# A change to a kernel

A Trainium2 kernel in raw Bass. Each change is traced through the code before it is run; then its result is given, and at the end why.

## The inputs

From the reference program:

~~~python
D_MODEL = 1024
BATCH = 1
SEQ = 256
DEPTH = 2
BLOCK = 128
EPS = 1e-6
NEG = -1e30
MLA_HEADS = 8
MLA_Q_RANK = 256
MLA_KV_RANK = 128
MLA_NOPE = 64
MLA_ROPE = 32
MLA_V = 64
MLA_WIDTH = MLA_HEADS * MLA_V
ROPE_THETA = 10000.0
SWA_HEADS = 8
SWA_KV_HEADS = 2
SWA_GROUP = SWA_HEADS // SWA_KV_HEADS
SWA_HEAD_DIM = 64
SWA_WINDOW = 128
SWA_WIDTH = SWA_HEADS * SWA_HEAD_DIM
SWA_KV_WIDTH = SWA_KV_HEADS * SWA_HEAD_DIM
DIFF_HEADS = 4
DIFF_HEAD_DIM = 64
DIFF_WIDTH = DIFF_HEADS * 2 * DIFF_HEAD_DIM
REL_BUCKETS = 32
REL_MAX_DIST = 128
REL_HEADS = SWA_HEADS + DIFF_HEADS
N_BRANCH = 3
IN_SPLITS = (MLA_Q_RANK, MLA_KV_RANK, MLA_ROPE, MLA_WIDTH,
             SWA_WIDTH, SWA_KV_WIDTH, SWA_KV_WIDTH, SWA_WIDTH,
             DIFF_WIDTH, DIFF_WIDTH, DIFF_WIDTH, DIFF_WIDTH,
             N_BRANCH * D_MODEL)
IN_COLS = sum(IN_SPLITS)
DEPTH_2 = 1
GRID_W = 64
CTX_LEN = 256
NA_HEAD_DIM = 64
N_NA_HEADS = (D_MODEL // 2) // NA_HEAD_DIM
NA_WIN_H = 8
NA_WIN_W = 16
def setup_inputs(seed=0):
    out = dict(first_inputs(seed))
    for name, value in second_inputs(seed + 1).items():
        if name != "x":
            out[name + "_2"] = value
    return out
def setup_inputs(seed=0):
    import zlib
    import numpy as np
    out = dict(_drawn_inputs(seed))
    spreads = {}
    factors = {'g_q': 2.696, 'sink': 8.0, 'g_post2_2': 4.34, 'na_rpb_2': 7.704}
    for name, (base, spread) in spreads.items():
        noise = np.random.default_rng([zlib.crc32(name.encode()), seed]).standard_normal(out[name].shape)
        drawn = base * np.exp(spread * noise) if base else spread * noise
        out[name] = jnp.asarray(drawn.astype(out[name].dtype))
    for name, factor in factors.items():
        out[name] = (out[name] * factor).astype(out[name].dtype)
    return out
~~~

## The kernel

This version passes the check below. Parts that the changes do not touch are left out, as marked.

~~~python
from contextlib import ExitStack
import math
import numpy as np
import concourse.bass as bass
from concourse import mybir
ALU = mybir.AluOpType
ACT = mybir.ActivationFunctionType
F32 = mybir.dt.float32
U32 = mybir.dt.uint32
AX_X = mybir.AxisListType.X
P = 128
D = 1024
S = 256
KT = D // P
TT = S // P
LAYERS = 2
EPS = 1e-6
NEG = -1e30
SPLIT = dict(cq=256, ckv=128, kr=32, za=512, qb=512, kb=128, vb=128, zb=512, qc=512, kc=512, vc=512, zc=512, g=3 * D)
COL, _o = {}, 0
for _k, _n in SPLIT.items():
    COL[_k] = _o
    _o += _n
IN_COLS = _o
MLA_H, NOPE, ROPE, VD = 8, 64, 32, 64
QK = NOPE + ROPE
BAND = 3 * P
REL = 512
SLOT = 4 * 512
RING = 6
MRING = 13
def layer_loads():
    loads = []
    def chunk(name, rows, c0, w):
        for r in range(0, rows, 512):
# ... lines 36 to 48 stand in the diff
        chunk("w_in", D, COL[z], 512)
    for c in range(6):
        chunk("w_in", D, COL["g"] + 512 * c, 512)
        if c < 4:
            chunk("mods_next", D, 512 * c, 512)
    for w in ("w_o_swa", "w_o_diff", "w_o_mla"):
        for c in range(2):
            loads.append((w, 0, 4, 512 * c, 512))
    for c in range(2):
        chunk("w_out", D, 512 * c, 512)
    return loads
LOADS = layer_loads()
NLOAD = len(LOADS)
assert NLOAD % RING == 0
def layer_jobs():
    jobs = []
    for i in range(4):
        jobs.append(("xT", i, ()))
    i = 0
# ... lines 68 to 82 stand in the diff
    for g in range(6):
        jobs += [("g", 2 * g, (i, i + 1)), ("g", 2 * g + 1, (i, i + 1))]
        i += 2
        if g < 4:
            jobs.append(("ada", g, (i, i + 1)))
            i += 2
        if 1 <= g < 5:
            jobs.append(("modT", g - 1, ()))
    for b in range(3):
        for j in range(4):
            jobs.append(("wo", 4 * b + j, (i + j // 2,)))
        i += 2
    for t in range(2):
        jobs += [("wout", 2 * t + c, (i + 2 * c, i + 2 * c + 1)) for c in range(2)]
    i += 4
    assert i == NLOAD
    return jobs
JOBS = layer_jobs()
NJOB = len(JOBS)
BANKS = 3
assert NJOB % BANKS == 0, NJOB
FIRST_FILL = next(n for n, j in enumerate(JOBS) if j[0] == "z")
FIRST_WO = next(n for n, j in enumerate(JOBS) if j[0] == "wo")
JOB_OF = {}
for _n, _j in enumerate(JOBS):
    JOB_OF[_j[0], _j[1]] = _n
MIDDLE = JOBS[JOB_OF["rotk", 0]:FIRST_FILL]
GATE_LOADS = {i: 1 + (r > 0) for i, (name, r, _, _, _) in enumerate(LOADS) if name == "mods_now"}
# ... lines 111 to 126 left out
def share(jobs, first, last, parts, t):
    pieces = []
    for j in range(first, last):
        cost = {"ada": 1 / 3, "mod": 1 / 3, "modT": 1 / 10, "modT2": 1 / 10}.get(jobs[j][0])
# ... lines 131 to 134 left out
    for (j, quarters, _), p in zip(pieces, part):
        if p == t:
            mine[j] = mine.get(j, ()) + quarters
# ... lines 138 to 145 left out
    kind, h, _ = UNITS[u]
# ... lines 147 to 213 left out
for _set in range(2):
# ... lines 215 to 218 left out
    NCONST.append(_o)
# ... lines 220 to 226 left out
def na_onehot():
    qc, kc = np.arange(64)[:, None], np.arange(64)[None, :]
    dc = np.clip(kc - qc + 15, 0, 30)
    w0 = np.clip(qc - 8, 0, 48)
    out = np.zeros((32, 64, 64), np.float32)
    inside = (kc >= w0) & (kc < w0 + 16)
    out[np.where(inside, dc, 0), qc, kc] = inside
# ... lines 234 to 240 left out
VV, _o = {}, 0
for _k, _n in dict(c=8, c2=8, cc2=8, gpre1=8, gpre2=8, bsh1=8, bsc1=8, bsh2=8, bsc2=8, lbl=8, hgn=128).items():
    VV[_k] = (_o, _o + _n)
    _o += _n
NVV = _o
class Signal:
    def __init__(self, sem, per=0, base=0):
        self.sem, self.per, self.base, self.l, self.n = sem, per, base, 0, 0
    def enter(self, l):
        self.l, self.n = l, 0
    def at(self, l, k):
        assert not isinstance(l, int) or l * self.per + k + self.base > 0, "a wait that has nothing to wait for"
        assert isinstance(l, int) or k + self.base > 0, "a wait that may be against zero"
        return l * self.per + k + self.base
    def up(self):
        self.n += 1
        return 1
    def last(self):
        return self.at(self.l, self.n)
NA_H, HG_H, CH = 8, 4, 32
NCHUNK = 2 * S // CH
IN2 = {k: 512 * i for i, k in enumerate(("qn", "kn", "vn", "qh", "zf", "zb", "ih", "gh"))}
ORDER2 = ("kn", "vn", "qn", "qh", "zf", "zb", "gh", "ih")
MODS_AFTER = {"ih": (0, 1, 2, 3)}
def second_loads():
    loads = []
# ... lines 267 to 283 stand in the diff
    return loads
LOADS2 = second_loads()
OWN_GATE = {i: 1 + (r > 0) for i, (name, r, _, _, _) in enumerate(LOADS2) if name == "mods_now"}
LAST_GATE = {i: 1 + (r > 0) for i, (name, r, _, c0, _) in enumerate(LOADS2) if name == "w_mods" and c0 >= 2 * D}
SCAN_MODS = ((("mod", 0), ("mod", 1)), (("modT2", 0), ("mod", 2), ("modT2", 1), ("mod", 3)),
             (("modT2", 2), ("modT2", 3)), (("gate3", 0), ("gate3", 1)))
def second_jobs():
    jobs = [("cT", i, ()) for i in range(4)]
    i, n = {}, 0
# ... lines 293 to 312 stand in the diff
    jobs += [("gh", n, i["gh"]) for n in range(2)]
    jobs += [("ih", n, i["ih"]) for n in range(4)]
    for d in range(2):
        jobs += [("A", 2 * d + t, ()) for t in range(2)]
    jobs += [("kkT", d, ()) for d in range(2)]
    for h in range(HG_H):
        jobs.append(("kvc", h, ()))
        jobs += [("kv", 2 * h + d, ()) for d in range(2)]
        if h + 1 < HG_H:
            jobs += [("kkT", 2 * (h + 1) + d, ()) for d in range(2)]
        jobs += [(k, n, i[n] if k == "mod" else ()) for k, n in SCAN_MODS[h]]
    jobs += [("oT", n, ()) for n in range(2)]
    for c in range(2):
        jobs += [("wo2", 2 * c + t, (out_load + 2 * c, out_load + 2 * c + 1)) for t in range(2)]
    jobs += [("xT3", i, ()) for i in range(4)]
    return jobs
JOBS2 = second_jobs()
JOB2 = {(j[0], j[1]): n for n, j in enumerate(JOBS2)}
LAST2 = {i: n for n, j in enumerate(JOBS2) for i in j[2]}
FILL2, AFTER_FILL2 = JOB2["tqh", 0], JOB2["ih", 0]
UNITS2 = 2 * NA_H
TICKS2 = UNITS2 + 1
def unit2(t):
    return 2 * (t // 4) + t % 2, t // 2 % 2
def fill2_shares(t):
# ... lines 338 to 348 left out
def expert_loads():
    loads, used, n = [], [], 0
    for e in range(NE):
        for kt in range(8):
            n += kt < 7
            for kind in ("gate", "up"):
                loads.append((e, kind, kt))
                used.append(n if kt < 7 else n + 1)
        for i in range(11):
            loads.append((e, "down", i))
            n += i % 2 == 0 and i < 10
            used.append(n if i < 10 else n + 1)
    return loads, used
def slots_full(loads):
    total, full = [0] * MRING, []
    for n, (_, kind, i) in enumerate(loads):
        total[n % MRING] += 32 if (kind, i) == ("down", 10) else 16
        full.append(total[n % MRING])
# ... lines 367 to 370 left out
def blocks_kernel(nc, A, out):
    scr_t5 = nc.dram_tensor("t5_rows", (12, 32, REL), F32, kind="Internal").ap()
    scr_na = nc.dram_tensor("na_rows", (120, 4096), F32, kind="Internal").ap()
    with ExitStack() as ctx:
        arena = ctx.enter_context(nc.sbuf_tensor("arena", [P, 53200], F32))
# ... lines 376 to 385 left out
        ring = take(RING * SLOT).rearrange("p (s n) -> p s n", s=RING)
# ... lines 387 to 395 left out
        G1 = take(D)
# ... lines 397 to 405 left out
        vc = take(2 * 512)
# ... lines 407 to 417 left out
        mrow = take(2 * 512)
# ... lines 419 to 436 left out
        vbv, vcv, vmv = view(vb, 2, P), view(vc, 2, 512), view(vm, 2, 512)
# ... lines 438 to 460 left out
        row2_b, row2_g = arena[:, b2 + 1024:b2 + 2048], arena[:, b2 + 2048:b2 + 3072]
# ... lines 462 to 469 left out
        ring_full = [sem(f"ring_full{i}") for i in range(RING)]
# ... lines 471 to 481 left out
        cx_in, row_in, cst2_in = sem("context_in"), sem("gate_rows_in"), sem("tables_2_in")
# ... lines 483 to 531 left out
        def gate_rows(dve, loads, half, turns, cond, acc):
            both = [i for i, n in sorted(loads.items()) if n == half]
            for i in both:
                dve.wait_ge(ring_full[(MOD_LOADS + i) % RING], 16 * (turns + (MOD_LOADS + i) // RING + 1))
            for k in range(4):
                for c, i in enumerate(both):
                    a, w = acc[:, 512 * c:512 * c + 512], ring[:, (MOD_LOADS + i) % RING, 512 * k:512 * k + 512]
                    kt = 4 * (half - 1) + k
                    if kt == 0:
                        ins = nc.vector.tensor_scalar(a, w, cav[:, kt, cond:cond + 1], None, ALU.mult)
                    else:
                        if kt == 4:
                            dve.wait_ge(gate_read.sem, gate_read.at(0, gate_read.n - 1 + c))
                        else:
                            dve.wait_ge(gate_own.sem, gate_own.at(0, gate_own.n - 1 + (c if kt in (3, 7) else 0)))
                        ins = nc.vector.scalar_tensor_tensor(a, w, cav[:, kt, cond:cond + 1], a, ALU.mult, ALU.add)
                    if kt == 7:
                        ins.then_inc(gate_sum.sem, gate_sum.up())
                    elif kt == 3:
                        ins.then_inc(gate_read.sem, gate_read.up())
                    else:
                        ins.then_inc(gate_own.sem, gate_own.up())
        def partial_rows(b):
            return b.rearrange("p (a k c) -> p a c k", a=4, k=4)[:, :, 0:3, :]
        def dram(name, l, r, k, c0, w):
            if name in ("mods_now", "mods_next"):
                name, l = "w_mods", l + (name == "mods_next")
# ... lines 559 to 561 left out
        def _(sp):
# ... lines 563 to 565 left out
            for i in range(MOD_LOADS):
                if i >= RING:
                    sp.wait_ge(job_done.sem, made(0, FIRST_MODS.index(("ada", (i - RING) // 2)) - PRE))
                s_ = i % RING
                src = A["w_mods"][0, 512 * (i % 2):512 * (i % 2) + 512, 512 * (i // 2):512 * (i // 2) + 512]
                sp.dma_start(view(ring[:, s_, :], 4, 512), src.rearrange("(k p) c -> p k c", p=P)).then_inc(ring_full[s_], 16)
            for l in range(LAYERS):
                for i, (name, r, k, c0, w) in enumerate(LOADS):
                    if i - RING in GATE_LOADS:
                        half_read = gate_read if GATE_LOADS[i - RING] == 1 else gate_sum
                        sp.wait_ge(half_read.sem, half_read.at(l, 2))
                    elif i >= RING:
                        sp.wait_ge(job_done.sem, made(l, LAST_USER[i - RING]))
                    elif l > 0:
                        sp.wait_ge(job_done.sem, made(l - 1, LAST_USER[i - RING + NLOAD]))
                    else:
                        sp.wait_ge(job_done.sem, made(0, FIRST_MODS.index(("ada", (MOD_LOADS + i - RING) // 2)) - PRE))
                    s_ = (MOD_LOADS + i) % RING
                    sp.dma_start(view(ring[:, s_, 0:k * w], k, w), dram(name, l, r, k, c0, w)).then_inc(ring_full[s_], 16)
        @block.tensor
        def _(pe):
# ... lines 587 to 593 left out
            for j, (kind, c) in enumerate(FIRST_MODS, -PRE):
                b = bank[j % BANKS]
                pe.wait_ge(reader(j), free(0, j))
                if kind == "ada":
                    for h in range(2):
                        i = 2 * c + h
                        pe.wait_ge(ring_full[i % RING], 16 * (i // RING + 1))
                        for k in range(4):
                            mm = pe.matmul(b[32 * k:32 * k + 32, :], cav[:, 4 * h + k, :], ring[:, i % RING, 512 * k:512 * k + 512],
                                           start=h == 0, stop=h == 1)
                else:
                    rows_job = FIRST_MODS.index(("ada", c)) - PRE
                    pe.wait_ge(reader(rows_job), taken(0, rows_job))
                    for i in range(4):
                        mm = pe.transpose(b[:, i * P:i * P + P], mrow[:, 512 * (c % 2) + i * P:512 * (c % 2) + i * P + P], ident)
# ... lines 609 to 612 left out
            for l in range(LAYERS):
                enter("pe", l)
                waited = set()
                def slot(i):
                    if i not in waited:
                        waited.add(i)
                        pe.wait_ge(ring_full[(MOD_LOADS + i) % RING], 16 * (l * (NLOAD // RING) + (MOD_LOADS + i) // RING + 1))
                    _, _, k, _, w = LOADS[i]
                    return view(ring[:, (MOD_LOADS + i) % RING, 0:k * w], k, w)
# ... lines 622 to 632 left out
                def job(j, quarters=WHOLE):
# ... lines 634 to 642 left out
                    elif kind == "modT":
                        pe.wait_ge(reader(JOB_OF["ada", n]), taken(l, JOB_OF["ada", n]))
                        for i in range(4):
                            c = 512 * (n % 2) + i * P
                            mm = pe.transpose(b[:, i * P:i * P + P], mrow[:, c:c + P], ident)
                    elif kind == "gate":
                        pe.wait_ge(gate_sum.sem, gate_sum.at(l, n + 1))
                        mm = pe.matmul(b, C("ones"), mrow[:, 512 * n:512 * n + 512], start=True, stop=True)
# ... lines 651 to 664 left out
                    elif kind in ("qb", "qc", "kc"):
# ... lines 666 to 673 left out
                    elif kind == "vc":
# ... lines 675 to 689 left out
                    elif kind == "rotq":
# ... lines 691 to 693 left out
                    elif kind == "kn":
# ... lines 695 to 827 left out
        def _(act):
# ... lines 829 to 834 left out
            for j, (kind, c) in enumerate(FIRST_MODS, -PRE):
                if kind == "ada":
                    act.wait_ge(job_done.sem, made(0, j))
                    nc.scalar.copy(mrow[:, 512 * (c % 2):512 * (c % 2) + 512], bank[j % BANKS]).then_inc(reader(j), 1)
# ... lines 839 to 844 left out
            for l in range(LAYERS):
# ... lines 846 to 884 left out
                for kind, n, _ in MIDDLE:
                    j = JOB_OF[kind, n]
                    b = bank[j % BANKS]
                    if kind == "qc":
                        copy_job(j, qcT[:, 512 * n:512 * n + 512], b)
                    elif kind == "vc":
# ... lines 891 to 893 left out
                    elif kind == "kn":
# ... lines 895 to 911 left out
                for t in range(TICKS):
# ... lines 913 to 922 left out
                    for j in fill_jobs(t):
# ... lines 924 to 931 left out
                        elif kind == "ada":
                            nc.scalar.copy(mrow[:, 512 * (n % 2):512 * (n % 2) + 512], bank[j % BANKS]).then_inc(reader(j), 1)
# ... lines 934 to 948 left out
                else:
# ... lines 950 to 952 left out
                    act.dma_start(row2_b, A["b_mod_2"][:, 2 * D:3 * D].to_broadcast([P, D])).then_inc(row_in, 16)
                    act.dma_start(row2_g, A["g_post1_2"].to_broadcast([P, D])).then_inc(row_in, 16)
# ... lines 955 to 1008 left out
        def _(dve):
# ... lines 1010 to 1035 left out
            for l in range(LAYERS):
                enter("dve", l)
                dve.wait_ge(lv_in, 16 * l + 16)
                if l == 0:
                    for c in range(4):
                        j = FIRST_MODS.index(("modT", c)) - PRE
                        dve.wait_ge(reader(j), taken(0, j))
                    nc.vector.tensor_tensor(AB[:, 0:16], mcv[:, 0:16, 0], lv[:, LV["bsh"][0]:LV["bsc"][1]], ALU.add).then_inc(ab_own.sem, ab_own.up())
                    dve.wait_ge(ab_own.sem, ab_own.last())
                    nc.vector.scalar_tensor_tensor(AB[:, 8:16], AB[:, 8:16], 1.0, L("gpre"), ALU.add, ALU.mult).then_inc(ab_ready.sem, ab_ready.up())
                dve.wait_ge(ab_ready.sem, ab_ready.at(l, 1))
                for t in range(2):
                    j = JOB_OF["xT", 2 * t + 1]
                    dve.wait_ge(job_done.sem, made(l, j))
                    for i in range(4):
                        ins = nc.vector.tensor_scalar(hTv[:, 4 + i, t * P:t * P + P], bank[j % BANKS][:, i * P:i * P + P],
                                                      AB[:, 12 + i:13 + i], AB[:, 4 + i:5 + i], ALU.mult, ALU.add)
                    ins.then_inc(reader(j), 1)
                if l == 0:
                    dve.wait_ge(pro_pe.sem, pro_pe.at(0, 1))
                    nc.vector.tensor_copy(T5S[0:12, :], MB[0:12, :]).then_inc(pro_v.sem, pro_v.up())
                    for g in range(4):
                        dve.wait_ge(pro_pe.sem, pro_pe.at(0, 2 + g))
                        nc.vector.tensor_copy(EN[0:120, 1024 * g:1024 * g + 512], (*SB, TB, OB)[g][0:120, :]).then_inc(pro_v.sem, pro_v.up())
                ll = L("lam").rearrange("p (a b c) -> p a b c", a=2, b=2)
# ... lines 1061 to 1067 stand in the diff
                nc.vector.tensor_scalar(lam[:, 4:5], lam[:, 4:5], L("laminit", 0, 1), None, ALU.subtract).then_inc(v_own.sem, v_own.up())
                dve.wait_ge(v_own.sem, v_own.last())
                nc.vector.tensor_scalar(lam[:, 5:6], L("gsub"), L("laminit", 1, 1), None, ALU.mult).then_inc(v_own.sem, v_own.up())
                dve.wait_ge(v_own.sem, v_own.last())
                dve.wait_ge(misc_done.sem, misc_done.at(l, 1))
                nc.vector.tensor_scalar(ms4, MB[:, 0:4], EPS, None, ALU.add).then_inc(ms_ready.sem, ms_ready.up())
                def columns(n):
# ... lines 1075 to 1081 stand in the diff
                nc.vector.scalar_tensor_tensor(ckv, ckv, L("gkv"), MB[:, S:2 * S], ALU.mult, ALU.mult).then_inc(misc_read.sem, misc_read.up())
                j = JOB_OF["kb", 0]
                dve.wait_ge(job_done.sem, made(l, j))
                nc.vector.tensor_copy(kbv[:, 0, :], bank[j % BANKS][:, 0:S]).then_inc(kb_ready.sem, kb_ready.up())
                dve.wait_ge(kb_swapped.sem, kb_swapped.at(l, 1))
                nc.vector.tensor_copy(kbv[:, 1, :], bank[j % BANKS][:, S:2 * S]).then_inc(reader(j), 1)
                R = slice(NOPE, QK)
                cos, sin = C("cos32")[R], C("sin32")[R]
                j = JOB_OF["rotk", 0]
                dve.wait_ge(job_done.sem, made(l, j))
                nc.vector.tensor_tensor(th[R, 0:S], bank[j % BANKS][R, 0:S], sin, ALU.mult).then_inc(v_own.sem, v_own.up())
                dve.wait_ge(v_own.sem, v_own.last())
                nc.vector.tensor_tensor(th[R, 512:512 + S], kav[R, 0, :], cos, ALU.mult).then_inc(v_own.sem, v_own.up())
                dve.wait_ge(v_own.sem, v_own.last())
# ... lines 1096 to 1101 stand in the diff
                        continue
                    j = JOB_OF[kind, n]
                    dve.wait_ge(job_done.sem, made(l, j))
                    if kind == "gate":
                        a = slice(512 * n, 512 * n + 512)
                        nc.vector.tensor_tensor(row_b[:, a], bank[j % BANKS], row_b[:, a], ALU.add).then_inc(v_own.sem, v_own.up())
                        dve.wait_ge(v_own.sem, v_own.last())
                        nc.vector.scalar_tensor_tensor(G1[:, a], row_b[:, a], 0.5, row_g[:, a], ALU.mult, ALU.mult).then_inc(reader(j), 1)
                        continue
                    if kind == "kc":
                        nc.vector.tensor_copy(kcT[:, 512 * n:512 * n + 512], bank[j % BANKS]).then_inc(reader(j), 1)
                        continue
                    two = lambda a: a.unsqueeze(1).to_broadcast([ROPE, 2, S])
                    q_ = qav[R, 2 * n:2 * n + 2, :]
                    tmp = view(th[:, 0:512], 2, S)[R]
                    nc.vector.tensor_tensor(tmp, view(bank[j % BANKS], 2, S)[R], two(sin), ALU.mult).then_inc(v_own.sem, v_own.up())
                    dve.wait_ge(v_own.sem, v_own.last())
                    nc.vector.tensor_tensor(q_, q_, two(cos), ALU.mult).then_inc(v_own.sem, v_own.up())
# ... lines 1120 to 1125 stand in the diff
                    b = view(SB[u % 2], 2, S)
                    dve.wait_ge(s_done.sem, s_done.at(l, u + 1))
                    if kind == "mla":
                        nc.vector.tensor_reduce(nmx[:, u % 3, :], b, AX_X, ALU.max).then_inc(v_own.sem, v_own.up())
                        dve.wait_ge(v_own.sem, v_own.last())
                        nc.vector.tensor_scalar(nmx[:, u % 3, :], nmx[:, u % 3, :], -QK ** -0.5, None, ALU.mult).then_inc(mx_ready.sem, mx_ready.up())
                        return
                    if u >= 3 and turns_upto(u - 3):
                        dve.wait_ge(t_done.sem, t_done.at(l, turns_upto(u - 3)))
                    hb = h if kind == "swa" else 8 + h
                    nc.vector.scalar_tensor_tensor(e[:, 0:S], b[:, 0, :], 0.125, bv[:, hb, P:3 * P], ALU.mult, ALU.add)
                    nc.vector.scalar_tensor_tensor(e[:, S:2 * S], b[:, 1, :], 0.125, bv[:, hb, 0:2 * P], ALU.mult, ALU.add).then_inc(v_own.sem, v_own.up())
                    dve.wait_ge(v_own.sem, v_own.last())
                    nc.vector.tensor_reduce(nmx[:, u % 3, :], view(e, 2, S), AX_X, ALU.max).then_inc(v_own.sem, v_own.up())
                    dve.wait_ge(v_own.sem, v_own.last())
                    if kind == "swa":
                        nc.vector.tensor_scalar(nmx[:, u % 3, :], nmx[:, u % 3, :], L("sink", h, 1), -1.0,
                                                ALU.max, ALU.mult).then_inc(mx_ready.sem, mx_ready.up())
                    else:
                        nc.vector.tensor_scalar(nmx[:, u % 3, :], nmx[:, u % 3, :], -1.0, None, ALU.mult).then_inc(mx_ready.sem, mx_ready.up())
                def normalise(u):
                    kind, h, c = UNITS[u]
                    i = u % 3
                    dve.wait_ge(exp_done.sem, exp_done.at(l, u + 1))
                    if kind == "swa":
# ... lines 1151 to 1249 left out
                for t in range(2):
# ... lines 1251 to 1256 left out
                    for c, j in enumerate(js):
                        a = slice(512 * c, 512 * c + 512)
                        nc.vector.scalar_tensor_tensor(xnv[:, t, a], bank[j % BANKS], rs[:, t:t + 1], G1[:, a],
# ... lines 1260 to 1270 left out
        mrow2, acc2 = at(b2, 1024), xn[:, D:2 * D]
# ... lines 1272 to 1334 left out
        L2 = LAYERS
# ... lines 1336 to 1338 left out
        def _(sp):
            for i, (name, r, k, c0, w) in enumerate(LOADS2):
                if i < RING:
                    sp.wait_ge(job_done.sem, made(L2 - 1, LAST_USER[i - RING + NLOAD]))
                elif i - RING in OWN_GATE:
                    half_read = gate_read if OWN_GATE[i - RING] == 1 else gate_sum
                    sp.wait_ge(half_read.sem, half_read.at(L2, 2))
                elif i - RING in LAST_GATE:
                    half_read = gate_read if LAST_GATE[i - RING] == 1 else gate_sum
                    sp.wait_ge(half_read.sem, half_read.at(L2, 4))
                else:
                    sp.wait_ge(job_done.sem, made(L2, LAST2[i - RING]))
                s_ = (MOD_LOADS + i) % RING
                src = (dram(name, LAYERS, r, k, c0, w) if name == "mods_now" else
                       A[name][LAYERS + 1 if name == "w_mods" else 0, r:r + k * P, c0:c0 + w].rearrange("(k p) c -> p k c", p=P))
                sp.dma_start(view(ring[:, s_, 0:k * w], k, w), src).then_inc(ring_full[s_], 16)
        @block.tensor
        def _(pe):
            waited = set()
            def slot(i):
                if i not in waited:
                    waited.add(i)
                    pe.wait_ge(ring_full[(MOD_LOADS + i) % RING], 16 * (L2 * (NLOAD // RING) + (MOD_LOADS + i) // RING + 1))
                _, _, k, _, w = LOADS2[i]
                return view(ring[:, (MOD_LOADS + i) % RING, 0:k * w], k, w)
            def job(j, quarters=WHOLE):
# ... lines 1365 to 1373 left out
                elif kind == "modT2":
                    pe.wait_ge(reader(JOB2["mod", n]), taken(L2, JOB2["mod", n]))
                    for i in range(4):
                        c = 512 * (n % 2) + i * P
                        mm = pe.transpose(b[:, i * P:i * P + P], mrow2[:, c:c + P], ident)
                elif kind in ("gate2", "gate3"):
                    pe.wait_ge(gate_sum.sem, gate_sum.at(L2, n + (1 if kind == "gate2" else 3)))
                    acc = mrow2 if kind == "gate2" else acc2
# ... lines 1382 to 1397 left out
                elif kind in ("tq", "tk", "tkc", "tqh") or (kind in ("zf", "zb")):
# ... lines 1399 to 1410 left out
                elif kind in ("rq", "rk"):
                    src = qT2 if kind == "rq" else rawk
                    pe.wait_ge(reader(JOB2["tq" if kind == "rq" else "tk", n]), taken(L2, JOB2["tq" if kind == "rq" else "tk", n]))
                    mm = pe.matmul(b, C("rot128"), src[:, 512 * n:512 * n + 512], start=True, stop=True)
                elif kind in ("nv", "ih", "gh"):
# ... lines 1416 to 1553 left out
        def _(act):
# ... lines 1555 to 1580 left out
            for n in range(4):
                j = JOB2["nv", n]
                out_job(j, vnav[:, n, :], bank2(j))
            for n in range(2):
                j = JOB2["tq", n]
# ... lines 1586 to 1623 left out
            for h in range(HG_H + 1):
# ... lines 1625 to 1639 left out
                if h >= 1:
                    for kind, n in SCAN_MODS[h - 1]:
                        if kind == "mod":
                            j = JOB2[kind, n]
                            out_job(j, mrow2[:, 512 * (n % 2):512 * (n % 2) + 512], bank2(j))
# ... lines 1645 to 1671 left out
        def _(pool):
            half = C("half")
            pool.wait_ge(cst2_in, 16)
            for t in range(2):
                for rq in range(2):
                    for h in range(NA_H):
                        src = bass.AP(tensor=scr_na.tensor, offset=(h * 15 + 7 - 2 * t - rq) * 4096,
                                      ap=[[64, 64], [4096, 4], [1, 64]])
                        pool.dma_start(nabv[64 * rq:64 * rq + 64, t, h, :].rearrange("p (a b) -> p a b", a=4), src).then_inc(nab_in, 16)
# ... lines 1681 to 1696 left out
                nc.gpsimd.tensor_tensor(rsn[:, 0:2], msn[:, 0:2], half[:, 0:2], ALU.pow).then_inc(rs2.sem, rs2.up())
        @block.vector
        def _(dve):
            l0, l1 = V("lbl", 0, 4), V("lbl", 4, 4)
            nc.vector.tensor_tensor(lb[:, 16:20], l0, l1, ALU.max).then_inc(own2.sem, own2.up())
            dve.wait_ge(own2.sem, own2.last())
            nc.vector.tensor_tensor(lb[:, 0:4], l0, lb[:, 16:20], ALU.subtract)
            nc.vector.tensor_tensor(lb[:, 4:8], l1, lb[:, 16:20], ALU.subtract).then_inc(lbs.sem, lbs.up())
            for i in (1, 3):
                j = JOB2["cT", i]
                dve.wait_ge(job_done.sem, made(L2, j))
                for k in range(2):
                    kt = 2 * i + k
                    ins = nc.vector.tensor_scalar(hcTv[:, kt, :], bank2(j)[:, k * S:k * S + S], AB1[1][:, 8 + kt:9 + kt],
                                                  AB1[1][:, kt:kt + 1], ALU.mult, ALU.add)
                ins.then_inc(reader(j), 1)
            for n in range(2):
                j = JOB2["tkc", n]
                dve.wait_ge(job_done.sem, made(L2, j))
                nc.vector.tensor_copy(kc2[:, 512 * n:512 * n + 512], bank2(j)).then_inc(reader(j), 1)
            for t in range(2):
                j = JOB2["xT2", 2 * t + 1]
                dve.wait_ge(job_done.sem, made(L2, j))
                for i in range(4):
                    ins = nc.vector.tensor_scalar(hTv[:, 4 + i, t * P:t * P + P], bank2(j)[:, i * P:i * P + P],
# ... lines 1722 to 1729 stand in the diff
                    a = slice(512 * n, 512 * n + 512)
                    dve.wait_ge(job_done.sem, made(L2, j))
# ... lines 1732 to 1738 stand in the diff
            nc.vector.reciprocal(lb[:, 12:16], lb[:, 8:12]).then_inc(own2.sem, own2.up())
            dve.wait_ge(own2.sem, own2.last())
            nc.vector.tensor_tensor(lb[:, 8:12], lb[:, 0:4], lb[:, 12:16], ALU.mult).then_inc(own2.sem, own2.up())
            dve.wait_ge(own2.sem, own2.last())
            nc.vector.tensor_scalar(lb[:, 12:16], lb[:, 8:12], -1.0, 1.0, ALU.mult, ALU.add).then_inc(own2.sem, own2.up())
# ... lines 1744 to 1749 stand in the diff
                    tmp = view(th[:, 0:512], 2, S)
                    nc.vector.tensor_tensor(tmp, view(bank2(j), 2, S), two(C("sinna")), ALU.mult).then_inc(own2.sem, own2.up())
                    dve.wait_ge(own2.sem, own2.last())
                    if kind == "rq":
                        q_ = qR2v[:, 2 * n:2 * n + 2, :]
                        nc.vector.tensor_tensor(q_, qT2v[:, 2 * n:2 * n + 2, :], two(C("cosna")), ALU.mult).then_inc(own2.sem, own2.up())
                        dve.wait_ge(own2.sem, own2.last())
                        nc.vector.tensor_tensor(q_, q_, tmp, ALU.add).then_inc(reader(j), 1)
                    else:
                        k_ = view(rawk[:, 512 * n:512 * n + 512], 2, S)
                        nc.vector.tensor_tensor(k_, k_, two(C("cosna")), ALU.mult).then_inc(own2.sem, own2.up())
                        dve.wait_ge(own2.sem, own2.last())
                        nc.vector.tensor_tensor(kr2v[:, 2 * n:2 * n + 2, :], k_, tmp, ALU.add).then_inc(reader(j), 1)
                    dve.wait_ge(reader(j), taken(L2, j))
            dve.wait_ge(nab_in, 16 * 32)
            for t in range(TICKS2):
                if t < UNITS2:
                    h, q = unit2(t)
                    i = t % 3
                    dve.wait_ge(s2.sem, s2.at(0, t + 1))
                    if t >= 3:
                        dve.wait_ge(t2.sem, t2.at(0, t - 2))
                    nc.vector.scalar_tensor_tensor(Ev[:, i, 0:S], SB[t % 2][:, 0:S], 0.125, nabv[:, q, h, :], ALU.mult, ALU.add)
                    nc.vector.tensor_scalar(Ev[:, i, S:2 * S], SB[t % 2][:, S:2 * S], 0.125, None, ALU.mult).then_inc(own2.sem, own2.up())
                    dve.wait_ge(own2.sem, own2.last())
# ... lines 1775 to 1812 left out
                mine = lambda a: heads(a)[:, :, S:].rearrange("p h (c i) -> p h c i", i=CH)
                others = lambda a: heads(a)[:, :, 0:S]
                EZd = EZ[:, 2048 * d:2048 * d + 2048]
                ends = mine(CS2[d])[:, :, :, CH - 1:CH].to_broadcast([P, 4, 8, CH])
                dve.wait_ge(cs2.sem, cs2.at(0, d + 1))
                for h in range(4):
                    ins = nc.vector.tensor_tensor_scan(view(CS2[d], 4, 512)[:, h, :], C("reset"), EZv[:, d, h, :], 0.0,
                                                       ALU.mult, ALU.add)
                ins.then_inc(own2.sem, own2.up())
                dve.wait_ge(own2.sem, own2.last())
                if d == 0:
                    nc.vector.tensor_tensor(others(KK[0]), others(CS2[0])[:, :, S - 1:S].to_broadcast([P, 4, S]),
                                            others(CS2[0]), ALU.subtract)
                    nc.vector.tensor_tensor(mine(KK[0]), ends, mine(CS2[0]), ALU.subtract).then_inc(bx2.sem, bx2.up())
                else:
                    nc.vector.tensor_tensor(KK[1], CS2[1], EZd, ALU.subtract).then_inc(own2.sem, own2.up())
                    dve.wait_ge(own2.sem, own2.last())
                    nc.vector.tensor_tensor(mine(EZd), ends, mine(KK[1]), ALU.subtract).then_inc(bx2.sem, bx2.up())
            for d in range(2):
                dve.wait_ge(dx2.sem, dx2.at(0, d + 1))
                nc.vector.tensor_tensor(QDv[d], QDv[d], qhv, ALU.mult)
                nc.vector.tensor_tensor(KDv[d], KDv[d], view(Kb2[d], 4, 512)[:, :, S:], ALU.mult)
                nc.vector.tensor_tensor(KK[d], KK[d], Kb2[d], ALU.mult).then_inc(qk2.sem, qk2.up())
            for k in range(4):
                j = JOB2["A", k]
# ... lines 1838 to 1843 stand in the diff
                    js = [JOB2["kv", 2 * h + d] for d in range(2)]
                    for d in range(2):
                        if s_ == 0:
                            dve.wait_ge(kv_done.sem, kv_done.at(0, 2 * h + d + 1))
                        else:
                            dve.wait_ge(job_done.sem, made(L2, js[d]))
                    if s_ == 0:
                        dve.wait_ge(reader(JOB2["kvc", h]), taken(L2, JOB2["kvc", h]))
                    last = 3 if s_ == 0 else 2
                    for cc in range(last + 1):
                        for d in range(2):
                            i = 4 * s_ + cc
                            c = cc if d == 0 else 3 - cc
                            kv = (SB if s_ == 0 else [bank2(j) for j in js])[c // 2][:, S * d + c % 2 * P:S * d + c % 2 * P + P]
                            if cc == 0 and s_ > 0:
                                dve.wait_ge(kv_read.sem, kv_read.at(0, 2 * h + d + 1))
                            elif cc > 0:
                                dve.wait_ge(own2.sem, own2.at(0, own2.n - (0 if cc == last and d == 1 else 1)))
                            ins = nc.vector.scalar_tensor_tensor(S_[:, d, i + 1, :], S_[:, d, i, :],
                                                                 dec[:, d, h, chunk_at(d, i + 8) - 8:chunk_at(d, i + 8) - 7],
                                                                 kv, ALU.mult, ALU.add)
                            if cc < last:
                                ins.then_inc(own2.sem, own2.up())
                            elif s_ == 0:
                                ins.then_inc(kv_read.sem, kv_read.up())
                            else:
                                ins.then_inc(reader(js[1 - d]), 1)
                for kind, n in SCAN_MODS[h]:
                    if kind == "modT2":
                        j = JOB2[kind, n]
# ... lines 1874 to 1881 stand in the diff
            nc.vector.tensor_tensor(AB2[:, 8:16], mcv[:, 8:16, 1], V("bsc2"), ALU.add).then_inc(own2.sem, own2.up())
            dve.wait_ge(own2.sem, own2.last())
            nc.vector.scalar_tensor_tensor(AB2[:, 8:16], AB2[:, 8:16], 1.0, V("gpre2"), ALU.add, ALU.mult).then_inc(cols2.sem, cols2.up())
            dve.wait_ge(row3_in, 32)
            spread_gate("gate3", G2, xn[:, 0:D], G2)
            for t in range(2):
                dve.wait_ge(sq2.sem, sq2.at(0, 1 + t))
                nc.vector.tensor_reduce(msn[:, 4 * t:4 * t + 4], view(th[:, 512 * t:512 * t + 512], 4, P), AX_X, ALU.add).then_inc(own2.sem, own2.up())
                dve.wait_ge(own2.sem, own2.last())
                nc.vector.tensor_scalar(msn[:, 4 * t:4 * t + 4], msn[:, 4 * t:4 * t + 4], 1.0 / P, EPS, ALU.mult, ALU.add).then_inc(ms2.sem, ms2.up())
            for t in range(2):
                dve.wait_ge(rs2.sem, rs2.at(0, 1 + t))
                nc.vector.tensor_scalar(rsn[:, 4 * t:4 * t + 4], rsn[:, 4 * t:4 * t + 4], 0.5, None, ALU.mult).then_inc(own2.sem, own2.up())
                dve.wait_ge(own2.sem, own2.last())
                for h in range(4):
                    a = slice(h * P, h * P + P)
                    ins = nc.vector.scalar_tensor_tensor(HGv[:, t, a], OT[t][:, a], rsn[:, 4 * t + h:4 * t + h + 1],
                                                         GHv[:, t, a], ALU.mult, ALU.mult)
                ins.then_inc(hg2.sem, hg2.up())
            for n in range(4):
                j = JOB2["wo2", n]
                c, t = divmod(n, 2)
                dve.wait_ge(job_done.sem, made(L2, j))
                nc.vector.tensor_copy(xnv[:, t, 512 * c:512 * c + 512], bank2(j)).then_inc(reader(j), 1)
            dve.wait_ge(sq2.sem, sq2.at(0, 3))
# ... lines 1907 to 1911 left out
            for t in range(2):
                nc.vector.scalar_tensor_tensor(xnv[:, t, :], xnv[:, t, :], rsn[:, t:t + 1], G1, ALU.mult, ALU.mult).then_inc(own2.sem, own2.up())
# ... lines 1914 to 1933 left out
        def part(base, *sizes):
            out_ = []
            for n in sizes:
                out_.append(at(base, n))
# ... lines 1938 to 1944 left out
        Y = G1
# ... lines 1946 to 1965 left out
        def _(sp):
            for n, (e, kind, i) in enumerate(MLOADS):
# ... lines 1968 to 1990 left out
                else:
                    src = A["w_gate_2" if kind == "gate" else "w_up_2"][0, e, P * i:P * i + P, :]
# ... lines 1993 to 2000 left out
        def _(pe):
# ... lines 2002 to 2055 left out
            for e in range(NE):
# ... lines 2057 to 2063 left out
                for kt in range(8):
                    wg, wu = arrived(e, "gate", kt), arrived(e, "up", kt)
# ... lines 2066 to 2222 left out
def lay_out(inputs):
# ... lines 2224 to 2233 left out
    arrays["w_mods"] = np.concatenate([f["w_ada"], f["w_mod_2"][:, :, 0:3 * D], f["w_mod_2"][:, :, 3 * D:]])
    lv = []
    for l in range(LAYERS):
        lam_init = 0.8 - 0.6 * math.exp(-0.3 * l)
        lv.append(np.concatenate([
# ... lines 2239 to 2267 left out
~~~

## The check

Each version is built for the chip and then run in the instruction-level simulator with its race detector on. The run must end, and the outputs must be finite and agree with the reference within bounds. A version can fail by a data race, a semaphore race, a deadlock, NaN or inf, wrong values, a read of memory that it has not written, or a refusal by the build. The simulator fills memory that was never written with NaN and refuses most reads of bytes that still belong to an earlier tile. The race detector takes semaphore waits and drains, with what follows from them, as order. Queue order serves between TensorE's matmuls and transposes, except in the row-tile case below; on another engine it does not order a compute instruction's write after an earlier compute instruction's read, whatever the distance. It also counts as data races, when nothing orders them, two engines on one PSUM bank and 32-partition quadrant, reads included; two matmuls from different row tiles of one tiling mode into one bank and quadrant; and two Pool instructions in which different Q7 cores both read or both write the same 16 partitions, the cores being counted from each operand's start partition. A wait on an engine's compute instruction covers its earlier compute instructions. Most reads of SBUF or PSUM bytes last written under another tensor's name are refused, padding included.

## Change 1, to the kernel above

~~~diff
--- before.py
+++ after.py
@@ -36,13 +36,14 @@
             loads.append((name, r, min(4, (rows - r) // P), c0, w))
     chunk("w_in", D, 0, 416)
     chunk("w_in", D, COL["qb"], 512)
-    for r in (0, 512):
-        for c in (4, 5):
-            loads.append(("mods_now", r, 4, 512 * c, 512))
     chunk("w_in", D, COL["kb"], 256)
+    for c in (4, 5):
+        loads.append(("mods_now", 0, 4, 512 * c, 512))
     loads.append(("w_uq", 0, 2, 0, MLA_H * QK))
     chunk("w_in", D, COL["qc"], 512)
     loads.append(("w_ukv", 0, 1, 0, MLA_H * (NOPE + VD)))
+    for c in (4, 5):
+        loads.append(("mods_now", 512, 4, 512 * c, 512))
     chunk("w_in", D, COL["kc"], 512)
     chunk("w_in", D, COL["vc"], 512)
     for z in ("zb", "zc", "za"):
@@ -68,15 +69,15 @@
     jobs += [("cq", 0, (i, i + 1)), ("ckv", 0, (i, i + 1))]
     i += 2
     jobs += [("qb", 0, (i, i + 1)), ("qb", 1, (i, i + 1))]
-    i += 6
+    i += 2
     jobs += [("kb", 0, (i, i + 1)), ("vb", 0, (i, i + 1))]
-    i += 2
-    uq, qc, ukv, kc, vc = (i,), (i + 1, i + 2), (i + 3,), (i + 4, i + 5), (i + 6, i + 7)
-    i += 8
+    i += 4
+    uq, qc, ukv, kc, vc = (i,), (i + 1, i + 2), (i + 3,), (i + 6, i + 7), (i + 8, i + 9)
+    i += 10
     jobs += [("rotk", 0, ()), ("q", 0, uq), ("q", 1, uq), ("qc", 0, qc), ("rotq", 0, ()),
-             ("q", 2, uq), ("q", 3, uq), ("gate", 0, ()), ("qc", 1, qc), ("rotq", 1, ()), ("kn", 0, ukv), ("kn", 1, ukv),
-             ("gate", 1, ()), ("kc", 0, kc), ("rotq", 2, ()), ("kn", 2, ukv), ("kn", 3, ukv), ("kc", 1, kc), ("rotq", 3, ()), ("v", 0, ukv), ("vc", 0, vc),
-             ("v", 1, ukv), ("vc", 1, vc)]
+             ("q", 2, uq), ("q", 3, uq), ("qc", 1, qc), ("rotq", 1, ()), ("kn", 0, ukv), ("kn", 1, ukv),
+             ("kc", 0, kc), ("rotq", 2, ()), ("kn", 2, ukv), ("kn", 3, ukv), ("kc", 1, kc), ("rotq", 3, ()), ("v", 0, ukv), ("gate", 0, ()),
+             ("vc", 0, vc), ("gate", 1, ()), ("v", 1, ukv), ("vc", 1, vc)]
     for z in range(3):
         jobs += [("z", 2 * z, (i, i + 1)), ("z", 2 * z + 1, (i, i + 1))]
         i += 2
@@ -267,17 +268,16 @@
     for name in ORDER2:
         for r in (0, 512):
             loads.append(("w_in_2", r, 4, IN2[name], 512))
-        if name == "kn":
-            for r in (0, 512):
-                for c in (4, 5):
-                    loads.append(("mods_now", r, 4, 512 * c, 512))
-        for m in MODS_AFTER.get(name, ()):
-            for r in (0, 512):
-                loads.append(("w_mods", r, 4, 512 * m, 512))
+        if name in ("kn", "vn"):
+            for c in (4, 5):
+                loads.append(("mods_now", 0 if name == "kn" else 512, 4, 512 * c, 512))
         if name in MODS_AFTER:
             for r in (0, 512):
                 for c in (4, 5):
                     loads.append(("w_mods", r, 4, 512 * c, 512))
+        for m in MODS_AFTER.get(name, ()):
+            for r in (0, 512):
+                loads.append(("w_mods", r, 4, 512 * m, 512))
     for c in range(2):
         for r in (0, 512):
             loads.append(("w_out_2", r, 4, 512 * c, 512))
@@ -293,20 +293,21 @@
     for k in ORDER2:
         i[k] = (n, n + 1)
         n += 2
-        if k == "kn":
+        if k in ("kn", "vn"):
+            n += 2
+        if k in MODS_AFTER:
             n += 4
         for m in MODS_AFTER.get(k, ()):
             i[m] = (n, n + 1)
             n += 2
-        if k in MODS_AFTER:
-            n += 4
     out_load = n
     jobs += [("tkc", n, i["kn"]) for n in range(2)]
     jobs += [("xT2", n, ()) for n in range(4)]
     jobs += [("tk", n, i["kn"]) for n in range(2)]
-    jobs += [("nv", n, i["vn"]) for n in range(2)] + [("gate2", n, ()) for n in range(2)]
+    jobs += [("nv", n, i["vn"]) for n in range(2)]
     jobs += [("rk", n, ()) for n in range(2)] + [("nv", n, i["vn"]) for n in (2, 3)]
-    jobs += [("tq", n, i["qn"]) for n in range(2)] + [("rq", n, ()) for n in range(2)]
+    jobs += [("tq", n, i["qn"]) for n in range(2)] + [("gate2", n, ()) for n in range(2)]
+    jobs += [("rq", n, ()) for n in range(2)]
     jobs += [("tqh", n, i["qh"]) for n in range(2)]
     for z in ("zf", "zb"):
         jobs += [(z, n, i[z]) for n in range(4)]
@@ -1061,7 +1062,6 @@
                 nc.vector.tensor_tensor(th[:, 0:P].rearrange("p (a c) -> p a c", a=2), ll[:, :, 0, :], ll[:, :, 1, :], ALU.mult).then_inc(v_own.sem, v_own.up())
                 dve.wait_ge(v_own.sem, v_own.last())
                 nc.vector.tensor_reduce(lam[:, 0:2], th[:, 0:P].rearrange("p (a c) -> p a c", a=2), AX_X, ALU.add).then_inc(lam_sum.sem, lam_sum.up())
-                gate_rows(dve, GATE_LOADS, 1, l * (NLOAD // RING), 0, mrow)
                 dve.wait_ge(lam_exp.sem, lam_exp.at(l, 1))
                 nc.vector.tensor_tensor(lam[:, 4:5], lam[:, 3:4], lam[:, 2:3], ALU.subtract).then_inc(v_own.sem, v_own.up())
                 dve.wait_ge(v_own.sem, v_own.last())
@@ -1075,7 +1075,6 @@
                     j = JOB_OF["modT", n]
                     dve.wait_ge(job_done.sem, made(l, j))
                     nc.vector.tensor_reduce(mcv[:, 4 * n:4 * n + 4, :], partial_rows(bank[j % BANKS]), AX_X, ALU.add).then_inc(reader(j), 1)
-                gate_rows(dve, GATE_LOADS, 2, l * (NLOAD // RING), 0, mrow)
                 dve.wait_ge(misc_done.sem, misc_done.at(l, 2))
                 for i in range(2):
                     ins = nc.vector.scalar_tensor_tensor(cqv[:, i, :], cqv[:, i, :], L("gq", i, 1), MB[:, 0:S], ALU.mult, ALU.mult)
@@ -1096,6 +1095,7 @@
                 nc.vector.tensor_tensor(kav[R, :, :], th[R, 0:S].unsqueeze(1).to_broadcast([ROPE, 8, S]),
                                         th[R, 512:512 + S].unsqueeze(1).to_broadcast([ROPE, 8, S]), ALU.add).then_inc(reader(j), 1)
                 dve.wait_ge(reader(j), taken(l, j))
+                gate_rows(dve, GATE_LOADS, 1, l * (NLOAD // RING), 0, mrow)
                 dve.wait_ge(rows_in, 32 * l + 32)
                 for kind, n, _ in MIDDLE:
                     if kind not in ("kc", "rotq", "gate"):
@@ -1120,6 +1120,8 @@
                     dve.wait_ge(v_own.sem, v_own.last())
                     nc.vector.tensor_tensor(q_, q_, tmp, ALU.add).then_inc(reader(j), 1)
                     dve.wait_ge(reader(j), taken(l, j))
+                    if n == 2:
+                        gate_rows(dve, GATE_LOADS, 2, l * (NLOAD // RING), 0, mrow)
                 def before_exp(u):
                     kind, h, c = UNITS[u]
                     e = Ev[:, u % 3, :]
@@ -1722,8 +1724,6 @@
                                                   AB1[0][:, 12 + i:13 + i], AB1[0][:, 4 + i:5 + i], ALU.mult, ALU.add)
                 ins.then_inc(reader(j), 1)
             gate_rows(dve, OWN_GATE, 1, L2 * (NLOAD // RING), 1, mrow2)
-            gate_rows(dve, OWN_GATE, 2, L2 * (NLOAD // RING), 1, mrow2)
-            dve.wait_ge(row_in, 32)
             def spread_gate(kind, g_, r_, p_):
                 for n in range(2):
                     j = JOB2[kind, n]
@@ -1732,7 +1732,6 @@
                     nc.vector.tensor_tensor(r_[:, a], bank2(j), r_[:, a], ALU.add).then_inc(own2.sem, own2.up())
                     dve.wait_ge(own2.sem, own2.last())
                     nc.vector.tensor_tensor(g_[:, a], p_[:, a], r_[:, a], ALU.mult).then_inc(reader(j), 1)
-            spread_gate("gate2", G1, row2_b, row2_g)
             dve.wait_ge(lbx.sem, lbx.at(0, 1))
             nc.vector.tensor_tensor(lb[:, 8:12], lb[:, 0:4], lb[:, 4:8], ALU.add).then_inc(own2.sem, own2.up())
             dve.wait_ge(own2.sem, own2.last())
@@ -1744,6 +1743,10 @@
             dve.wait_ge(own2.sem, own2.last())
             two = lambda a: a.unsqueeze(1).to_broadcast([P, 2, S])
             for kind in ("rk", "rq"):
+                if kind == "rq":
+                    gate_rows(dve, OWN_GATE, 2, L2 * (NLOAD // RING), 1, mrow2)
+                    dve.wait_ge(row_in, 32)
+                    spread_gate("gate2", G1, row2_b, row2_g)
                 for n in range(2):
                     j = JOB2[kind, n]
                     dve.wait_ge(job_done.sem, made(L2, j))
@@ -1838,6 +1841,7 @@
                 dve.wait_ge(job_done.sem, made(L2, j))
                 mask = C("low" if k < 2 else "high").unsqueeze(1).to_broadcast([P, 4, P])
                 nc.vector.tensor_tensor(view(AT[:, 512 * k:512 * k + 512], 4, P), view(bank2(j), 4, P), mask, ALU.mult).then_inc(reader(j), 1)
+            gate_rows(dve, LAST_GATE, 1, L2 * (NLOAD // RING), 1, acc2)
             for h in range(HG_H):
                 S_ = SXv[h % 2]
                 for s_ in range(2):
@@ -1874,8 +1878,8 @@
                         dve.wait_ge(job_done.sem, made(L2, j))
                         nc.vector.tensor_reduce(mcv[:, 4 * n:4 * n + 4, :], partial_rows(bank2(j)), AX_X,
                                                 ALU.add).then_inc(reader(j), 1)
-                if h in (1, 2):
-                    gate_rows(dve, LAST_GATE, h, L2 * (NLOAD // RING), 1, acc2)
+                if h == 0:
+                    gate_rows(dve, LAST_GATE, 2, L2 * (NLOAD // RING), 1, acc2)
             dve.wait_ge(reader(JOB2["modT2", 2]), taken(L2, JOB2["modT2", 2]))
             dve.wait_ge(reader(JOB2["modT2", 3]), taken(L2, JOB2["modT2", 3]))
             nc.vector.tensor_tensor(AB2[:, 0:8], mcv[:, 0:8, 1], V("bsh2"), ALU.add)
~~~

### Trace

1. The hunks in order.
   - `layer_loads`: the kb chunk moves ahead of the gate loads. The four `mods_now` loads split into a first half after kb and a second half after w_ukv. This touches ring slots and `ring_full`.
   - `layer_jobs`: indices are re-counted. `gate 0` and `gate 1` move late in MIDDLE, between `v 0` and `v 1`. PSUM banks `j % 3` move with them.
   - `second_loads`: the own-gate halves go after kn and vn, and the last-gate loads go before the four mods.
   - `second_jobs`: matching indices. `gate2` moves after `tq`.
   - DVE, first part: `gate_rows` half 1 is removed after the lambda sums and added after rotk. Half 2 is removed before the cq scaling and added after `rotq 2`. It accumulates in `mrow`.
   - DVE, second part: half 2, the `row_in` wait and `spread_gate("gate2")` move between rk and rq.
   - DVE, scan: `LAST_GATE` half 1 moves before the scan and half 2 to the end of h = 0. Both accumulate in `acc2`.

2. First loads, by number. `chunk` steps rows by 512, so each D-row chunk gives two loads. The new numbering is: 0,1 the 416 columns; 2,3 qb; 4,5 kb; 6,7 gate half 1; 8 w_uq; 9,10 qc; 11 w_ukv; 12,13 gate half 2; 14,15 kc; 16,17 vc; 18 onward z. The old numbering was 4–7 gate, 8,9 kb, 10 uq, 11,12 qc, 13 ukv, 14,15 kc, 16,17 vc. The total is unchanged, so `assert NLOAD % RING == 0` holds.

3. Do the job indices follow? `i` is 2 after cq, and qb takes (2,3). After `i += 2`, kb/vb take (4,5). After `i += 4`, i is 8. Then `uq = (8,)`, `qc = (9, 10)`, `ukv = (11,)`, `kc = (14, 15)`, `vc = (16, 17)`, and `i += 10` gives 18. This matches step 2, and `assert i == NLOAD` keeps its sum: old 2+6+2+8 and new 2+2+4+10 are both 18. No wrong weights come from here.

4. Ring reuse. With `RING = 6`, load i overwrites load i−6, and SP issues in order with these waits:
   - load 8 on load 2 (qb) and load 9 on load 3;
   - loads 10,11 on 4,5, last used by `vb 0`;
   - loads 12,13 on gate loads 6,7, so `gate_read.at(l, 2)`;
   - load 14 on load 8, last used by `q 3`;
   - loads 15,16 on 9,10, last used by `qc 1`;
   - load 17 on load 11, which is w_ukv;
   - loads 18,19 on 12,13, so `gate_sum.at(l, 2)`.

5. Can loads 12,13 stall? They need DVE half 1, placed after rotk. `rotk 0` carries no load and follows kb/vb, and loads 6,7 wait only on 0,1. `q 0`, `q 1` and `qc 0` use loads 8–10, which come before 12. So half 1 is reached and this closes.

6. Can load 17 stall? The new tail of MIDDLE reads `("kc", 1, kc), ("rotq", 3, ()), ("v", 0, ukv), ("gate", 0, ()), ("vc", 0, vc), ("gate", 1, ()), ("v", 1, ukv), ("vc", 1, vc)`. The last job that names load 11 is `v 1`. The issuing branch is `elif i >= RING: sp.wait_ge(job_done.sem, made(l, LAST_USER[i - RING]))`, and i − RING = 11 is not in `GATE_LOADS`. So load 17 waits until `v 1` is done.

7. Who needs load 17? `("vc", 0, vc)` with vc = (16, 17). Rows 0–511 of the vc weights are in load 16 and rows 512–1023 in load 17. The contraction runs over all of D, so job `vc 0` needs both. It stands two places before `v 1`. PE's `slot(17)` does `pe.wait_ge(ring_full[(MOD_LOADS + i) % RING], ...)`, with a value that counts load 17's own arrival in that slot.

8. Does another order on PE break the chain? `made(l, j)` turns a job's place into a count of `job_done`, and ACT and DVE walk MIDDLE by the same numbers, so PE must finish jobs in list order. The body of the PE loop over MIDDLE and the definition of `LAST_USER` are left out. The printed sibling `LAST2 = {i: n for n, j in enumerate(JOBS2) for i in j[2]}` keeps the last job that names a load, and anything earlier for load 11 would overwrite w_ukv before `v 1` reads it.

9. Was the same chain open before the change? There ukv was load 13, so its slot went to load 19, a z load used only by fill jobs after MIDDLE. Load 17 replaced load 11, then a qc load, whose last user `qc 1` came early. The two additional loads now standing between ukv and kc move vc's second half onto w_ukv's slot, while `vc 0` still precedes `v 1`.

10. The cycle in full, layer 0. PE holds at `vc 0` for load 17. SP holds before issuing load 17 for `job_done` of `v 1`. `v 1` is behind `vc 0` on PE. DVE half 2 needs loads 12,13, which have arrived, so no other engine can release either side. No schedule avoids it, since both queues are in order for these waits.

11. The second loads. They number kn 0,1; gate half 1 2,3; vn 4,5; gate half 2 6,7; qn 8,9; qh 10,11; zf 12,13; zb 14,15; gh 16,17; ih 18,19; last gate 20–23; mods 24–31; out 32–35. The job counter goes 2, +2, 4–5, +2, and so on to `out_load` 32, which agrees. Load 12 waits on own half 2, run after rk and before rq. Loads 10,11 wait on vn's last user `nv 3`, ahead of `tq`. `tqh` uses 10,11 and comes later. No cycle appears.

12. The last gate. `mod 1` takes loads 26,27, which wait on half 1, now before the scan. `mod 2` takes 28,29, which wait on half 2, now at the end of h = 0; `modT2 0` and `mod 2` belong to `SCAN_MODS[1]`, so that order is open. Whether `acc2` is free before the scan rests on left-out lines.

13. Weighing. The second part shows no printed fault, and it is never reached. The first-layer cycle between load 17, `vc 0` and `v 1` is met on every schedule, before any output exists. The forecast is a stop with engines waiting on each other.

Verdict before the run: it deadlocks (chance of passing: 4 in 100).

### Result

The version deadlocked.

~~~text
DeadlockException: Deadlock detected!
simulate(): machine quiescent with 27 timeline(s) still parked — deadlock:
  Core 0: PE waits for SP, SP waits for PE.
  Core 0: PE is stuck at I-646 (Matmult, kernel.py:677): ring_full1 (Sem10
~~~

## Trying a fix

Steps 6, 7 and 10 found this cycle. PE's stuck Matmult I-646 on `ring_full1` is likely `vc 0` waiting for load 17, while SP awaits `v 1`. The repair here finishes `v 1`, the last user of w_ukv, before `vc 0`; swapping them leaves both gate jobs in place.

~~~diff
--- before.py
+++ after.py
@@ -78,5 +78,5 @@
              ("q", 2, uq), ("q", 3, uq), ("qc", 1, qc), ("rotq", 1, ()), ("kn", 0, ukv), ("kn", 1, ukv),
              ("kc", 0, kc), ("rotq", 2, ()), ("kn", 2, ukv), ("kn", 3, ukv), ("kc", 1, kc), ("rotq", 3, ()), ("v", 0, ukv), ("gate", 0, ()),
-             ("vc", 0, vc), ("gate", 1, ()), ("v", 1, ukv), ("vc", 1, vc)]
+             ("v", 1, ukv), ("gate", 1, ()), ("vc", 0, vc), ("vc", 1, vc)]
     for z in range(3):
         jobs += [("z", 2 * z, (i, i + 1)), ("z", 2 * z + 1, (i, i + 1))]
~~~

With `v 1` ahead of `vc 0`, load 17 can be issued without `vc 0`, the first job that needs it. The job count, load numbers and gate positions stay as they were; only `v 1` and `vc 0` exchange banks, and the bank counts follow the list. The remaining risk is a fault the stop hid, chiefly the earlier write of `acc2` before the scan, or a left-out line tied to the job order. The printed waits of the second part close. Chance of passing: 80 in 100.

The patched version passed the check.

The run confirms that finishing `v 1` before `vc 0` ends the deadlock and that the early write of `acc2` passes the check; the patched version was not run on a chip. The patch cures the fault: it removes the cycle and adds no wait. PE may still reach `vc 0` before load 17 is issued; what the new order gives is that the issue no longer waits for a job behind `vc 0`. It gives up only the place of `vc 0` between the two gate jobs, and every reordered load and moved `gate_rows` call of the change stays.

## Why change 1 failed

The rule comes from the code: where the old contents are not gate loads, SP refills a ring slot only after the last job that uses them, by `sp.wait_ge(job_done.sem, made(l, LAST_USER[i - RING]))`. Before the change w_ukv was load 13, refilled by z load 19. At that time load 17 refilled a qc half, whose last user `qc 1` came well before `vc 0`.

A chip would hang too (not run): the Trainium skill's page on debugging hangs lists unsatisfiable semaphore waits as a cause.

The trace in hindsight. The forecast before the first run was right. Steps 6, 7 and 10 decided it, and they hold. Step 8 rested on left-out lines, the definition of `LAST_USER` and PE's walk of MIDDLE; the PE and SP cycle in the message bears it out.

Step 12 left open whether `acc2` is free before the scan. The patched version keeps that placement and passes the check, so the deadlock hid no second fault that the check reports.

To carry over. When loads are reordered in a ring whose refills wait for the last user of the old contents, recompute load i against load i − RING. Check that the last user of load i − RING, and of every load before it, since SP issues in order, can finish without the first job that needs load i. Where both are on one engine's job list, the last user must come first.
